# A change to a kernel

A Trainium2 kernel in Tile. Each change is traced through the code before it is run; then its result is given, and at the end why.

## The inputs

From the reference program:

~~~python
D_MODEL = 1024
BATCH = 1
SEQ = 1024
DEPTH = 1
DEC_BATCH = 8
DEC_SEQ = 16
PAST_LEN = 256
CHUNK = 64
D_SSM = 512
SSM_GROUP = 16
N_SSM_GROUPS = D_SSM // SSM_GROUP
SSM_STATE = 64
D_POOL = 256
POOL_WINDOWS = (2, 4, 8, 16)
N_POOL_GROUPS = len(POOL_WINDOWS)
POOL_GROUP = D_POOL // N_POOL_GROUPS
POOL_BUF = max(POOL_WINDOWS) - 1
N_MEM = 256
MEM_HEADS = 4
D_MEM = 256
MEM_HEAD_DIM = D_MEM // MEM_HEADS
D_MIX = D_SSM + D_POOL + D_MEM
N_BRANCH = 3
D_FF = 2816
CONV_W = 3
EPS = 1e-6
DT_MIN = 1e-3
DT_MAX = 1e-1
kernel_name = "hybrid_streaming_encoder_step"
F32 = jnp.float32
~~~

The reference program's inputs, by name, type and shape:

~~~text
x_prompt: float32 [1, 1024, 1024]
x_sample: float32 [8, 16, 1024]
mem_prompt: float32 [1, 256, 1024]
cache_mem_k: float32 [1, 8, 256, 4, 64]
cache_mem_v: float32 [1, 8, 256, 4, 64]
state_ssm_re: float32 [1, 8, 32, 64]
state_ssm_im: float32 [1, 8, 32, 64]
state_pool: float32 [1, 8, 15, 256]
state_conv: float32 [1, 8, 2, 2816]
g_pre1: float32 [1, 1024]
w_in: float32 [1, 1024, 1024]
ssm_lam_re: float32 [1, 32, 64]
ssm_lam_im: float32 [1, 32, 64]
ssm_log_dt: float32 [1, 32]
ssm_b_re: float32 [1, 32, 64, 16]
ssm_b_im: float32 [1, 32, 64, 16]
ssm_c_re: float32 [1, 32, 16, 64]
ssm_c_im: float32 [1, 32, 16, 64]
ssm_d: float32 [1, 512]
w_glu: float32 [1, 512, 512]
b_glu: float32 [1, 512]
w_pool: float32 [1, 4, 64, 64]
pool_scale: float32 [1, 256]
g_mem: float32 [1, 1024]
w_mem_k: float32 [1, 1024, 256]
w_mem_v: float32 [1, 1024, 256]
w_gate: float32 [1, 1024, 3072]
b_gate: float32 [1, 3072]
w_br_ssm: float32 [1, 512, 1024]
w_br_pool: float32 [1, 256, 1024]
w_br_mem: float32 [1, 256, 1024]
w_out: float32 [1, 1024, 1024]
g_post1: float32 [1, 1024]
g_pre2: float32 [1, 1024]
w_ffn_up: float32 [1, 1024, 5632]
w_dw: float32 [1, 3, 2816]
b_dw: float32 [1, 2816]
w_ffn_down: float32 [1, 2816, 1024]
g_post2: float32 [1, 1024]
~~~

## The kernel

This version passes the check below. Parts that the changes do not touch are left out, as marked.

~~~python
from contextlib import ExitStack
import concourse.bass as bass
import concourse.tile as tile
from concourse import mybir
from concourse.masks import make_identity
F32 = mybir.dt.float32
F32R = mybir.dt.float32r
I32 = mybir.dt.int32
AF = mybir.ActivationFunctionType
OP = mybir.AluOpType
AX = mybir.AxisListType
PSUM = bass.MemoryType.PSUM
DRAM = bass.MemoryType.DRAM
NT = 1152
NFF = 22
EPS = 1e-6
NSG = 6
V_GPRE1, V_GPRE2, V_GMEM, V_BGATE, V_BGLU = 0, 8, 16, 24, 48
V_PSCALE, V_D, V_WDW, V_BDW, V_GPOST1, V_GPOST2, V_N = 52, 54, 58, 124, 146, 154, 162
C_INV, C_INVW, C_E16, C_N = 0, 32, 34, 50
LOG2E = 1.4426950408889634
LN2_HI, LN2_LO = 0.693145751953125, 1.42860682030941723212e-6
INV2PI = 0.15915494309189535
PI2_1, PI2_2, PI2_3 = 6.28125, 1.93500518798828125e-3, 3.0199159819567e-7
RMAGIC = 12582912.0
class K:
    def __init__(self, tc, ctx, I, O, dbg=None):
        self.tc, self.nc, self.ctx, self.I, self.O = tc, tc.nc, ctx, I, O
        self.dbg = dbg or {}
        self.const = ctx.enter_context(tc.tile_pool(name="const", bufs=1))
        self.mp = ctx.enter_context(tc.tile_pool(name="m", bufs=9))
        self.raw = ctx.enter_context(tc.tile_pool(name="raw", bufs=3))
        self.w1 = ctx.enter_context(tc.tile_pool(name="w1", bufs=6))
        self.dram = ctx.enter_context(tc.tile_pool(name="dram", bufs=1, space=DRAM))
        self.ps = ctx.enter_context(tc.tile_pool(name="ps", bufs=4, space=PSUM))
    def pc(self):
        return self.ps.tile([128, 512], F32, tag="c", name="pc")
    def sm(self):
        return self.ps.tile([128, 512], F32, tag="s", name="ps")
    def mtile(self, shape, dt=F32, name="mt"):
        return self.mp.tile(shape, dt, tag="m", name=name)
    def rawtile(self, shape, name="rawt"):
        return self.raw.tile(shape, F32, tag="raw", name=name)
    def dump(self, name, ap):
        if name in self.dbg:
            self.nc.sync.dma_start(self.dbg[name], ap)
    def split(self, hi, lo, src, eng=None):
        nc = self.nc
        nc.scalar.activation(hi, src, AF.Copy)
        (eng or nc.vector).tensor_sub(lo, src, hi)
    def load_raw(self, src, shape=(128, 8, 128)):
        r = self.rawtile(list(shape))
        self.nc.sync.dma_start(r, src)
        return r
    def load_w(self, src, shape=(128, 8, 128), pool=None, tag="w", dst=None, r=None):
        pool = pool or self.w1
        if r is None:
            r = self.load_raw(src, shape)
        if dst is None:
            dst = [pool.tile(list(shape), F32R, tag=tag, name=n) for n in ("whi", "wlo")]
        self.split(dst[0], dst[1], r)
        return dst
    def rsqrt(self, pool, ss, n):
        nc = self.nc
        v = pool.tile([128, n], F32, tag="rs_v", name="rs_v", bufs=2)
        nc.vector.tensor_scalar(v, ss, 1.0 / 1024, EPS, op0=OP.mult, op1=OP.add)
        y = pool.tile([128, n], F32, tag="rs_y", name="rs_y", bufs=2)
        t = pool.tile([128, n], F32, tag="rs_t", name="rs_t", bufs=2)
        ti, yi = t.bitcast(I32), y.bitcast(I32)
        nc.vector.tensor_scalar(ti, v.bitcast(I32), 1, None, op0=OP.logical_shift_right)
        nc.vector.tensor_scalar(yi, ti, -1, 1597463007, op0=OP.mult, op1=OP.add)
        for _ in range(3):
            nc.vector.scalar_tensor_tensor(t, y, -0.5, y, op0=OP.mult, op1=OP.mult)
            nc.vector.tensor_mul(t, t, v)
            nc.vector.scalar_tensor_tensor(y, t, 1.5, y, op0=OP.add, op1=OP.mult)
        return y
    def row_bcast(self, pool, rs, n, bank=None):
        nc = self.nc
        d = pool.tile([128, n, 128], F32, tag="tmp", name="diag")
        nc.vector.tensor_mul(d, self.ident[:, None, :].to_broadcast([128, n, 128]),
                             rs[:, :, None].to_broadcast([128, n, 128]))
        b = (self.sm() if bank is None else bank)[:, 0:n * 128]
        nc.tensor.matmul(b, self.ones, d.rearrange("p t n -> p (t n)"), start=True, stop=True)
        return b
    def mm3(self, out, whi, wlo, xhi, xlo, start, stop):
        nc = self.nc
        nc.tensor.matmul(out, whi, xhi, start=start, stop=False)
        nc.tensor.matmul(out, whi, xlo, start=False, stop=False)
        nc.tensor.matmul(out, wlo, xhi, start=False, stop=stop)
    def consts(self):
        nc, c = self.nc, self.const
        self.vec = c.tile([128, V_N], F32, name="vec")
        nc.scalar.dma_start(self.vec, self.I["vec"])
        self.cst = c.tile([128, C_N], F32, name="cst")
        nc.scalar.dma_start(self.cst, self.I["cst"])
        self.ident = c.tile([128, 128], F32, name="ident")
        make_identity(nc, self.ident)
        self.ones = c.tile([128, 128], F32, name="ones")
        nc.gpsimd.memset(self.ones, 1.0)
    def feat_split(self, x, hi, lo, col, ks):
        nc = self.nc
        for k in ks:
            g = self.vec[:, col + k:col + k + 1]
            nc.scalar.activation(hi[:, k, :], x[:, k, :], AF.Copy, scale=g)
            nc.vector.scalar_tensor_tensor(lo[:, k, :], x[:, k, :], g, hi[:, k, :], op0=OP.mult, op1=OP.subtract)
    def feat_rms(self, P, x, n, engs):
        nc = self.nc
        ss = self.sm()[:, 0:n]
        for a in range(4):
            sq = P.tile([128, 2, n * 128], F32, tag="sq", name="sq")
            xa = x[:, 2 * a:2 * a + 2]
            if engs[a] is nc.scalar:
                nc.scalar.activation(sq, xa, AF.Square)
            else:
                engs[a].tensor_mul(sq, xa, xa)
            for k in range(2):
                for t in range(n):
                    nc.tensor.matmul(ss[:, t:t + 1], sq[:, k, t * 128:t * 128 + 128], self.ones[:, 0:1],
                                     start=(a, k, t) == (0, 0, 0), stop=(a, k, t) == (3, 1, n - 1))
        return self.rsqrt(P, ss, n)
    def h_load(self, c):
        x = self.mtile([128, 8, 384], F32, "xT")
        for a in range(4):
            self.nc.sync.dma_start(x[:, 2 * a:2 * a + 2], self.I["xT"][c][:, 2 * a:2 * a + 2])
        return x
    def h_split(self, x):
        hi = self.mtile([128, 8, 384], F32R, "hhi")
        lo = self.mtile([128, 8, 384], F32R, "hlo")
        self.hhi.append(hi)
        self.hlo.append(lo)
        self.feat_split(x, hi, lo, V_GPRE1, range(8))
    def h_rms(self, P, c, x, engs):
        rs = self.feat_rms(P, x, 3, engs)
        self.nc.scalar.activation(self.rb[:, c, :], self.row_bcast(P, rs, 3), AF.Copy)
    def proj(self, w, c, nk, xhi, xlo, wk=0, bank=None):
        whi, wlo = w
        b = (self.pc() if bank is None else bank)[:, 0:384]
        for kt in range(nk):
            self.mm3(b, whi[:, wk + kt, :], wlo[:, wk + kt, :], xhi(kt, c), xlo(kt, c), kt == 0, kt == nk - 1)
        return b
    def hx(self):
        return (lambda kt, c: self.hhi[c][:, kt, :]), (lambda kt, c: self.hlo[c][:, kt, :])
    @staticmethod
    def ch(c):
        return slice(c * 384, c * 384 + 384)
    def z_tile(self, w, c):
        return self.proj(w, c, 8, *self.hx())
    def scaled(self, P, c, b):
        sg = P.tile([128, 384], F32, tag="sg", name="sg")
        self.nc.vector.tensor_mul(sg, b, self.rb[:, c, :])
        return sg
    @staticmethod
    def pieces(c):
        return (((0, 2, 0, 144, 0), (2, 1, 0, 96, 288)),
                ((2, 1, 96, 144, 0), (3, 2, 0, 144, 48), (5, 1, 0, 48, 336)),
                ((5, 1, 48, 144, 0), (6, 2, 0, 144, 96)))[c]
    def mem_load(self):
        x = self.mtile([128, 8, 256], F32, "mem")
        for a in range(2):
            self.nc.sync.dma_start(x[:, 4 * a:4 * a + 4], self.I["memT"][:, 4 * a:4 * a + 4])
        return x
    def mem_prep(self, P, x):
        nc = self.nc
        mhi = self.mtile([128, 8, 256], F32R, "mhi")
        mlo = self.mtile([128, 8, 256], F32R, "mlo")
        self.feat_split(x, mhi, mlo, V_GMEM, range(8))
        rs = self.feat_rms(P, x, 2, [nc.gpsimd] * 4)
        rsm = P.tile([128, 2], F32, tag="rsm", name="rsm")
        nc.vector.tensor_copy(rsm, rs)
        rbs = P.tile([128, 256], F32, tag="find", name="rbs")
        nc.scalar.activation(rbs, self.row_bcast(P, rsm, 2), AF.Copy)
        return mhi, mlo, rsm, rbs
    def mem_kv(self, P, mem, nm, ws):
        nc = self.nc
        mhi, mlo, rs, rbs = mem
        kvs = P.tile([128, 2, 256], F32, tag="tmp", name="kvs")
        kv = [self.sm()[:, 0:256] for _ in range(2)]
        for h in range(2):
            whi, wlo = ws[h]
            for o in range(2):
                sl = slice(o * 128, o * 128 + 128)
                for k in range(4):
                    kt = 4 * h + k
                    if nm == "mk":
                        self.mm3(kv[o], whi[:, k, sl], wlo[:, k, sl], mhi[:, kt, :], mlo[:, kt, :], kt == 0, kt == 7)
                    else:
                        self.mm3(kv[o], mhi[:, kt, sl], mlo[:, kt, sl], whi[:, k, :], wlo[:, k, :], kt == 0, kt == 7)
        for o in range(2):
            if nm == "mk":
                nc.vector.tensor_mul(kvs[:, o, :], kv[o], rbs)
            else:
                nc.scalar.activation(kvs[:, o, :], kv[o], AF.Copy, scale=rs[:, o:o + 1])
        nc.sync.dma_start(self.O[nm], kvs)
    def start(self, P, pair, done):
        nc = self.nc
        self.hhi, self.hlo = [], []
        sh = (128, 4, 256)
        I = self.I
        V, G = nc.vector, nc.gpsimd
        x0 = self.h_load(0)
        rw = [self.load_raw(I["w_in"][m]) for m in pair]
        xm = self.mem_load()
        w = [self.load_w(None, r=rw[0])]
        self.h_split(x0)
        w.append(self.load_w(None, r=rw[1]))
        self.h_rms(P, 0, x0, (V, G, V, G))
        for i in range(2):
            done(pair[i], 0, self.z_tile(w[i], 0))
        x1 = self.h_load(1)
        wk = [self.load_w(I["w_mk"][h], sh) for h in range(2)]
        mem = self.mem_prep(P, xm)
        self.mem_kv(P, mem, "mk", wk)
        self.h_split(x1)
        self.h_rms(P, 1, x1, [G] * 4)
        for i in range(2):
            done(pair[i], 1, self.z_tile(w[i], 1))
        x2 = self.h_load(2)
        wv = [self.load_w(I["w_mv"][h], sh) for h in range(2)]
        self.mem_kv(P, mem, "mv", wv)
        self.h_split(x2)
        self.h_rms(P, 2, x2, [G] * 4)
        for i in range(2):
            done(pair[i], 2, self.z_tile(w[i], 2))
    def ssm_params(self, P):
        nc = self.nc
        V = nc.vector
        self.pp = pp = P
        par = pp.tile([128, 3, 16], F32, name="par", tag="par")
        nc.scalar.dma_start(par, self.I["lam"])
        lr, li = par[:, 0, :], par[:, 1, :]
        self.sm_n = 0
        def T(shape=(128, 16)):
            self.sm_n += 1
            return pp.tile(list(shape), F32, name=f"pr{self.sm_n}", tag=f"pr{self.sm_n}", bufs=1)
        ni = T()
# ... lines 236 to 248 left out
        dt, mag, x = T(), T(), T()
        V.tensor_copy(x, par[:, 2, :])
        exp(dt, x)
        V.tensor_mul(x, lr, dt)
# ... lines 253 to 256 left out
        V.tensor_scalar(tn, th, INV2PI, RMAGIC, op0=OP.mult, op1=OP.add)
# ... lines 258 to 264 left out
        nc.scalar.activation(sc, sc, AF.Sin)
        sn, cs = sc[:, 0], sc[:, 1]
        self.PW = PW = T((128, 2, 9, 16))
        V.memset(PW[:, 0, 8, :], 1.0)
        V.memset(PW[:, 1, 8, :], 0.0)
        V.tensor_mul(PW[:, 0, 7, :], mag, cs[:, 0, :])
        V.tensor_mul(PW[:, 1, 7, :], mag, sn[:, 0, :])
        t1, t2 = T((128, 4, 16)), T((128, 4, 16))
        def cpow(dst, src, by):
            n = dst[1] - dst[0]
            d, s = slice(9 - dst[1], 9 - dst[0]), slice(9 - src[1], 9 - src[0])
            by = 8 - by
            br = PW[:, 0, by:by + 1, :].to_broadcast([128, n, 16])
            bi = PW[:, 1, by:by + 1, :].to_broadcast([128, n, 16])
            V.tensor_mul(t1[:, :n], PW[:, 0, s], br)
            V.tensor_mul(t2[:, :n], PW[:, 1, s], bi)
            V.tensor_sub(PW[:, 0, d], t1[:, :n], t2[:, :n])
            V.tensor_mul(t1[:, :n], PW[:, 0, s], bi)
            V.tensor_mul(t2[:, :n], PW[:, 1, s], br)
            V.tensor_add(PW[:, 1, d], t1[:, :n], t2[:, :n])
# ... lines 285 to 306 left out
        self.bc = bc = P.tile([128, 4, 16, 16], F32, tag="bc", name="bc")
        nc.sync.dma_start(bc, self.I["bc"])
        tm = P.tile([128, 576], F32, tag="tg", name="tm")[:, :512].rearrange("p (i b c) -> p i b c", i=2, b=16)
        G = nc.gpsimd
        zr = z[:, 0, :, None].to_broadcast([128, 16, 16])
        zi = z[:, 1, :, None].to_broadcast([128, 16, 16])
        G.tensor_mul(tm[:, 0], bc[:, 1], zi)
        G.tensor_mul(tm[:, 1], bc[:, 0], zi)
# ... lines 315 to 318 left out
        self.bb = bc[:, 0:2]
        self.w8 = (cs[:, 1, :], sn[:, 1, :])
        self.h0 = P.tile([128, 2, 16, 8], F32, tag="h0", name="h0")
        nc.sync.dma_start(self.h0, self.I["st"])
        self.fin = P.tile([128, 2, 16], F32, tag="fin", name="fin")
        self.find = P.tile([128, 2, 16, 8], F32, tag="find", name="find")
        self.dump("PW", PW)
        self.dump("bb", self.bb)
        self.ar = [self.mtile([128, 3072], F32, f"ar{i}") for i in range(3)]
    def ssm_table(self, P, q):
        V = self.nc.vector
        bq = slice(4 * q, 4 * q + 4)
        W = self.ar[2][:, 1024 * (q % 2):1024 * (q % 2) + 1024].rearrange("p (i b k) -> p i b k", i=2, b=4)
        for i in range(2):
            V.tensor_copy(W[:, i, :, 0], self.w8[i][:, bq])
        L = 1
        while L < 128:
            br = W[:, 0, :, L - 1:L].to_broadcast([128, 4, L])
            bi = W[:, 1, :, L - 1:L].to_broadcast([128, 4, L])
            a = P.tile([128, 256], F32, tag="tw", name="wa")[:, :4 * L].rearrange("p (b k) -> p b k", b=4)
            b = P.tile([128, 256], F32, tag="tw", name="wb")[:, :4 * L].rearrange("p (b k) -> p b k", b=4)
            s, d = slice(0, L), slice(L, 2 * L)
            V.tensor_mul(a, W[:, 0, :, s], br)
            V.tensor_mul(b, W[:, 1, :, s], bi)
# ... lines 343 to 348 left out
    def ssm_prep(self, P, q):
        nc = self.nc
        G, V = nc.gpsimd, nc.vector
        bq = slice(4 * q, 4 * q + 4)
        PW = self.PW
        def pw(i, t0, n):
            return PW[:, i, t0:t0 + n, bq].rearrange("p t b -> p b t")[:, :, :, None].to_broadcast([128, 4, n, 16])
        def cf(a, n):
            return a[:, bq, None, :].to_broadcast([128, 4, n, 16])
        br, bi = cf(self.bb[:, 0], 8), cf(self.bb[:, 1], 8)
        BA = self.ar[2][:, 2048:3072].rearrange("p (i b t c) -> p i b t c", i=2, b=4, t=8)
        tm = P.tile([128, 576], F32, tag="tg", name="tg")[:, :512].rearrange("p (b t c) -> p b t c", b=4, t=8)
# ... lines 361 to 367 left out
        CA = P.tile([128, 2, 4, 9, 16], F32, tag="CA", name="CA")
        tm = P.tile([128, 576], F32, tag="tg", name="tg").rearrange("p (b t c) -> p b t c", b=4, t=9)
# ... lines 370 to 376 left out
        BAT = ar[:, 0:1024].rearrange("p (b i n) -> p b i n", b=4, i=2)
# ... lines 378 to 400 left out
        gs = P.tile([128, 128], F32, tag="gs", name="gs")
# ... lines 402 to 404 left out
        DG = self.DG[q]
        nc.sync.dma_start(DG[0:8].rearrange("s c (g d) -> (c g) s d", g=8), gs.rearrange("p (s c) -> p s c", s=8))
        Ts = P.tile([128, 8, 128], F32, tag="CA", name="Ts")
# ... lines 408 to 411 left out
    def ssm_main(self, P, q, D, prep):
        nc = self.nc
        G, V = nc.gpsimd, nc.vector
        BAT, Cs, Tq, W = prep
        U = P.tile([128, 8, 144], F32, tag="U", name="U")
# ... lines 417 to 429 left out
        def tmp(n=512, w=4):
            return P.tile([128, 576], F32, tag="tmp", name="tmp")[:, :n].rearrange("p (b k) -> p b k", b=w)
        Vt = P.tile([128, 2, 4, 128], F32, tag="V", name="V")
# ... lines 433 to 440 left out
        R = tmp()
# ... lines 442 to 444 left out
        Y = Vt
# ... lines 446 to 448 left out
        Xs = P.tile([128, 4, 2, 144], F32, tag="Xs", name="Xs")
# ... lines 450 to 462 left out
        sm = P.tile([128, 4, 4, 8], F32, tag="sd", name="sd")
# ... lines 464 to 479 left out
        Yo = P.tile([128, 8, 144], F32, tag="Yo", name="Yo")
# ... lines 481 to 489 left out
        DY = self.dram.tile([8, 16, 8, 144], F32, tag="DY", name="DY", bufs=4)
        nc.sync.dma_start(DY.rearrange("o c g k -> (o c) g k"), Yo)
        return DY
    def ssm_out(self, P):
        nc = self.nc
        nc.scalar.dma_start(self.O["ssm_p"], self.fin)
        nc.scalar.dma_start(self.O["ssm_s"], self.find)
    def pool_load(self, P, pb):
        nc = self.nc
        E = P.tile([128, 8, 162], F32, tag="U", name="E")
        nc.gpsimd.memset(E[:, :, 0:2], 0.0)
        sp = P.tile([128, 8, 8, 2], F32, tag="pst", name="pst")
        nc.sync.dma_start(sp, self.I["pst"][pb])
        D = self.Dz[4 + pb].rearrange("j p k -> p j k")
        nc.sync.dma_start(E[:, :, 2:130], D[:, :, 0:128])
        dz = P.tile([128, 8, 16], F32, tag="pst", name="dz")
# ... lines 506 to 512 left out
    def shift_add(self, out, x, s, rows=slice(0, 128)):
        V = self.nc.vector
        if s < 8:
            V.tensor_add(out[rows, s:8, :], x[rows, s:8, :], x[rows, 0:8 - s, :])
            V.tensor_add(out[rows, 0:s, 1:162], x[rows, 0:s, 1:162], x[rows, 8 - s:8, 0:161])
        else:
            V.tensor_add(out[rows, :, 1:162], x[rows, :, 1:162], x[rows, :, 0:161])
    def pool_branch(self, P, pb, E):
        nc = self.nc
        V, G = nc.vector, nc.gpsimd
        def grow(src, s, rows=slice(0, 128)):
            t = P.tile([128, 8, 162], F32, tag={2: "Xs", 4: "Yo"}.get(s, "U"), name=f"S{s}")
            G.memset(t[rows, :, 0:1], 0.0)
            self.shift_add(t, src, s, rows)
            return t
        diff = P.tile([128, 8, 144], F32, tag="Xs" if pb else "Yo", name="diff")
        def fin(S, rows):
            w = self.cst[rows, C_INVW + pb:C_INVW + pb + 1]
            tab = self.cst[rows, C_INV + 16 * pb:C_INV + 16 * pb + 16].rearrange("p (j k) -> p j k", j=8)
            V.tensor_mul(S[rows, :, 2:4], S[rows, :, 2:4], tab)
            V.tensor_sub(diff[rows, :, 0:2], S[rows, :, 2:4], E[rows, :, 2:4])
            V.scalar_tensor_tensor(diff[rows, :, 2:128], S[rows, :, 4:130], w, E[rows, :, 4:130], op0=OP.mult, op1=OP.subtract)
            for k in range(2):
                V.scalar_tensor_tensor(diff[rows, :, 128 + k:144:2], S[rows, :, 132 + k:162:4], w,
                                       E[rows, :, 132 + k:162:4], op0=OP.mult, op1=OP.subtract)
        lo, hi = slice(0, 64), slice(64, 128)
# ... lines 539 to 552 left out
        wp = P.tile([128, 128], F32, tag="gs", name="wp")
        nc.sync.dma_start(wp, self.I["w_pool"][pb])
        for c in range(3):
            b = self.sm()[:, 0:384]
            nc.tensor.matmul(b, wp, df[:, self.ch(c)], start=True, stop=True)
            yp = P.tile([128, 384], F32, tag="tmp", name="ypool")
            nc.scalar.activation(yp, b, AF.Copy, scale=self.vec[:, V_PSCALE + pb:V_PSCALE + pb + 1])
            nc.sync.dma_start(self.Dpool[pb][:, self.ch(c)], yp)
    def attention_decode(self, P):
        nc = self.nc
        cq = P.tile([128, 768], F32, tag="CA", name="cq")
# ... lines 564 to 574 left out
        for b in range(8):
            if b % 2 == 0:
                ck = P.tile([128, 2, 2, 256], F32, tag="U", name="ck")
# ... lines 578 to 583 left out
        mx = P.tile([128, 4], F32, tag="mxd", name="mx")
# ... lines 585 to 587 left out
        rs = P.tile([128, 4], F32, tag="rsum", name="rsum")
        p = P.tile([128, 4, 256], F32, tag="bc", name="pd")
        for h in range(4):
            nc.scalar.activation(p[:, h, :], sc[h // 2][:, h % 2, :], AF.Exp, bias=mx[:, h:h + 1], scale=0.125,
                                 accum_out=rs[:, h:h + 1])
        nc.vector.reciprocal(rs, rs)
        nc.vector.tensor_mul(p, p, rs[:, :, None].to_broadcast([128, 4, 256]))
        PT = P.tile([128, 4, 2, 128], F32, tag="V", name="PT")
        for a in range(2):
            t = self.sm().rearrange("p (h m l) -> p h m l", h=2, m=2)
            for h in range(2):
                for m in range(2):
                    nc.tensor.transpose(t[:, h, m, :], p[:, 2 * a + h, m * 128:(m + 1) * 128], self.ident)
            nc.vector.tensor_copy(PT[:, 2 * a:2 * a + 2], t)
        yield
        od = self.sm().rearrange("p (b h s) -> p b h s", b=8, h=2)
        for b in range(8):
            if b % 2 == 0:
                cv = P.tile([128, 2, 2, 256], F32, tag="U", name="cv")
                nc.sync.dma_start(cv, self.I["cv"][b // 2])
            for hp in range(2):
                for m in range(2):
                    nc.tensor.matmul(od[:, b, hp, :], cv[:, b % 2, m, hp * 128:hp * 128 + 128],
                                     PT[:, 2 * (b // 4) + hp, m, 32 * (b % 4):32 * (b % 4) + 32], start=m == 0, stop=m == 1)
        ot = P.tile([128, 2, 8, 16], F32, tag="tmp", name="otd")
        for hp in range(2):
            for e in range(2):
                es = slice(64 * e, 64 * e + 64)
                nc.vector.tensor_copy(ot[es, hp].rearrange("p j (b k) -> p b j k", k=2),
                                      od[es, :, hp, 16 * e:16 * e + 16].rearrange("p b (j k) -> p b j k", k=2))
# ... lines 618 to 620 left out
    def attention(self, P, pools):
        nc = self.nc
        a0, a1 = [self.mtile([128, 3072], F32R, f"at{i}") for i in range(2)]
        a2 = self.mtile([128, 3072], F32, "at2")
        Qh = a0[:, 0:2048].rearrange("p (h j k) -> p h j k", h=2, j=8)
        Ql = a1[:, 0:2048].rearrange("p (h j k) -> p h j k", h=2, j=8)
# ... lines 627 to 630 left out
        r = P.tile([128, 2, 256], F32, tag="tmp", name="kr")
        nc.sync.dma_start(r, self.O["mk"])
        self.split(Kh, Kl, r)
        for hp in range(2):
            r = P.tile([128, 8, 128], F32, tag="U", name="qr")
            nc.sync.dma_start(r, self.Dq[hp].rearrange("p (j k) -> p j k", j=8)[:, :, 0:128])
            self.split(Qh[:, hp], Ql[:, hp], r)
        r = P.tile([128, 2, 2, 2, 64], F32, tag="tmp", name="vr")
        nc.sync.dma_start(r.rearrange("p m a e d -> p m (a e d)"), self.O["mv"])
        nc.gpsimd.memset(a2[:, 0:1024], 1.0)
        vh = va.rearrange("p m (a e) d -> p m a e d", e=2)
        for e in range(2):
            nc.gpsimd.tensor_copy(vh[:, :, :, e, 64 * e:64 * e + 64], r[:, :, :, e, :])
        sel = P.tile([4, 4, 128], F32R, tag="tg", name="sel")
        nc.vector.tensor_copy(sel, self.ident[0:4, 0:4, None].to_broadcast([4, 4, 128]))
        mx = P.tile([128, 8, 2, 2], F32, tag="mx", name="mx")
        mT = a1[0:4, 2048:3072].rearrange("p (j k) -> p j k", j=8)
        for j in range(8):
            sc = [self.sm().rearrange("p (h m) -> p h m", h=2) for _ in range(2)]
            for e in range(2):
                es = slice(64 * e, 64 * e + 64)
                for hp in range(2):
                    nc.tensor.matmul(sc[e][:, hp, :], Qh[es, hp, j, :], Kh[es, hp, :], start=True, stop=True)
                nc.vector.tensor_reduce(mx[:, j, e, :], sc[e], axis=AX.X, op=OP.max)
            if j == 3:
                next(dec)
        for g in range(2):
            t = self.sm()
            for j in range(4):
                nc.tensor.transpose(t[0:4, j * 128:j * 128 + 128], mx[:, 4 * g + j].rearrange("p e h -> p (e h)"), self.ident)
            nc.scalar.activation(mT[:, 4 * g:4 * g + 4], t[0:4].rearrange("p (j k) -> p j k", j=4), AF.Copy, scale=-1.0)
        next(dec)
        pools[0]()
        n = 0
        for g in range(2):
            gs = slice(4 * g, 4 * g + 4)
            for hp in range(2):
                yt = P.tile([128, 4, 128], F32, tag="tmp", name="yt")
                yf = yt.rearrange("p j k -> p (j k)")
                for e in range(2):
                    es, zs = slice(64 * e, 64 * e + 64), slice(64 - 64 * e, 128 - 64 * e)
                    pT = a2[:, 1024 + 1024 * (n % 2):2048 + 1024 * (n % 2)].rearrange("p (m l) -> p m l", m=2)
                    n += 1
                    for m in range(2):
                        s = self.sm()
                        ms = slice(128 * m, 128 * m + 128)
                        nc.tensor.matmul(s, Kh[es, hp, ms], Qh[es, hp, gs], start=True, stop=False)
                        nc.tensor.matmul(s, Kh[es, hp, ms], Ql[es, hp, gs], start=False, stop=False)
                        nc.tensor.matmul(s, Kl[es, hp, ms], Qh[es, hp, gs], start=False, stop=False)
                        nc.tensor.matmul(s, sel[:, 2 * e + hp, :], mT[:, gs], start=False, stop=True)
                        nc.scalar.activation(pT[:, m, :], s, AF.Exp, scale=0.125)
                    o = self.sm()
                    for m in range(2):
                        nc.tensor.matmul(o, va[:, m, 2 * hp + e, :], pT[:, m, :], start=m == 0, stop=m == 1)
                    nc.vector.reciprocal(yf[es], o[zs])
                    nc.vector.tensor_mul(yf[es], o[es], yf[es])
# ... lines 687 to 690 left out
    def phase1(self):
        nc, tc = self.nc, self.tc
        D = self.dram
        self.Dmem = D.tile([2, 128, NT], F32, name="Dmem")
        self.Dpool = D.tile([2, 128, NT], F32, name="Dpool")
        self.Dz = [D.tile([8, 128, 144], F32, name=f"Dz{m}") for m in range(6)]
        self.DG = [D.tile([16, 16, 128], F32, name=f"DG{q}") for q in range(4)]
        self.Dq = D.tile([2, 128, NT], F32, name="Dq")
        self.Dsg = D.tile([8 + NSG, 3, 128, 384], F32, name="Dsg")
        self.rbs = ExitStack()
        self.rb = self.rbs.enter_context(tc.tile_pool(name="rb", bufs=1)).tile([128, 3, 384], F32, name="rb")
        with ExitStack() as ctx:
            def pool(name, bufs):
                return ctx.enter_context(tc.tile_pool(name=name, bufs=bufs))
            P = _Multi(pool("p1", 1), {"U": pool("p1u", 2), "tmp": pool("p1m", 2), "sg": pool("p1s", 3),
                                       "tw": pool("p1w", 2), "pst": pool("p1t", 2)})
            P.alias = {"sq": "U"}
            def done(m, c, b):
                sg = self.scaled(P, c, b)
                if m >= 6:
                    nc.sync.dma_start(self.Dq[m - 6][:, self.ch(c)], sg)
                    return
                for j, n, k0, k1, col in self.pieces(c):
                    nc.sync.dma_start(self.Dz[m][j:j + n, :, k0:k1].rearrange("j p k -> p j k"),
                                      sg[:, col:col + n * (k1 - k0)].rearrange("p (j k) -> p j k", j=n))
            def z(m):
                w = self.load_w(self.I["w_in"][m])
                for c in range(3):
                    done(m, c, self.z_tile(w, c))
            zero = P.tile([128, 128], F32, tag="gs", name="zero")
            nc.gpsimd.memset(zero, 0.0)
            for q in range(4):
                nc.scalar.dma_start(self.DG[q][8:16].rearrange("s c n -> (s c) n"), zero)
            self.pout = P.tile([128, 2, 8, 18], F32, tag="pout", name="pout")
            self.start(P, (0, 1), done)
            self.ssm_params(P)
            for m in (2, 3, 6, 7, 4, 5):
                z(m)
            self.DY = []
            prep = [self.ssm_prep(P, q) for q in range(2)]
            for q in range(4):
                self.DY.append(self.ssm_main(P, q, self.Dz[q], prep[q]))
                if q < 2:
                    prep.append(self.ssm_prep(P, q + 2))
            self.ssm_out(P)
            def pools(pb):
                self.pool_branch(P, pb, self.pool_load(P, pb))
            self.attention(P, [lambda: pools(0), lambda: pools(1)])
            nc.sync.dma_start(self.O["pool"], self.pout)
            for f in range(8 + NSG):
                m = 8 + f if f < 8 else f - 8
                with tc.high_priority():
                    gw = self.load_w(self.I["w_gate"][m])
                for c in range(3):
                    b = self.proj(gw, c, 8, *self.hx())
                    with tc.high_priority():
                        nc.sync.dma_start(self.Dsg[f, c], self.gate(P, m, b, c))
    def gate(self, P, m, b, c):
        sg = self.scaled(P, c, b)
        self.nc.scalar.activation(sg, sg, AF.Sigmoid, bias=self.vec[:, V_BGATE + m:V_BGATE + m + 1])
        return sg
    def load_gate(self, P, f, c):
        sg = P.tile([128, 384], F32, tag="pl", name="sgl")
        self.nc.sync.dma_start(sg, self.Dsg[f, c])
        return sg
    def load_op(self, P, D, nk, c, ssm=False):
        op = []
        for k in range(nk):
            r = self.rawtile([128, 384], "br")
            if ssm:
                for j, n, k0, k1, col in self.pieces(c):
                    for i in range(n):
                        self.nc.sync.dma_start(r[:, col + 144 * i:col + 144 * i + k1 - k0],
                                               D[k][7 - j - i, :, :, k0:k1].rearrange("c g k -> (c g) k"))
            else:
                self.nc.sync.dma_start(r, D[k][:, self.ch(c)])
            op.append(self.split_op(P, r))
        return op
    def split_op(self, P, r):
        t = [P.tile([128, 384], F32R, tag="op", name=n) for n in ("ohi", "olo")]
        self.split(t[0], t[1], r)
        return t
    @staticmethod
    def opx(op):
        return (lambda kt, c: op[c][kt][0]), (lambda kt, c: op[c][kt][1])
    def glu(self, P, w, c):
        nc = self.nc
        y = self.load_op(P, self.DY, 4, c, ssm=True)
        out = []
        for o in range(4):
            b = self.proj(w[o // 2], c, 4, lambda kt, c: y[kt][0], lambda kt, c: y[kt][1], wk=4 * (o % 2))
            sg = P.tile([128, 384], F32, tag="sg", name="sg")
            nc.scalar.activation(sg, b, AF.Sigmoid, bias=self.vec[:, V_BGLU + o:V_BGLU + o + 1])
            ys = P.tile([128, 384], F32, tag="pl", name="ys")
            nc.gpsimd.tensor_add(ys, y[o][0].bitcast(F32), y[o][1].bitcast(F32))
            nc.vector.tensor_mul(sg, ys, sg)
            out.append(self.split_op(P, sg))
        return out
    def branch(self, P, gw, bw, nk, wk, g, f, c, x):
        if gw is None:
            sg = self.load_gate(P, 8 + f, c)
        else:
            sg = self.gate(P, 8 * g + f, self.proj(gw, c, 8, *self.hx()), c)
        b = self.proj(bw, c, nk, *x, wk=wk, bank=self.sm())
        m = self.merged[c][:, f, :]
        if g == 2:
            self.nc.vector.tensor_mul(m, b, sg)
        else:
            self.nc.vector.tensor_mul(sg, b, sg)
            self.nc.gpsimd.tensor_add(m, m, sg)
    def phase_g(self):
        nc, tc = self.nc, self.tc
        with ExitStack() as ctx:
            def pool(name, bufs):
                return ctx.enter_context(tc.tile_pool(name=name, bufs=bufs, reuse_waits="tile"))
            P = _Multi(pool("gp", 1), {"op": pool("gop", 30), "sg": pool("gsg", 4), "pl": pool("gpl", 3)})
            om, op = [], []
            for c in range(3):
                om.append(self.load_op(P, self.Dmem, 2, c))
                op.append(self.load_op(P, self.Dpool, 2, c))
            om, op = self.opx(om), self.opx(op)
            self.merged = [self.mtile([128, 8, 384], F32, f"mg{c}") for c in range(3)]
            for f in range(8):
                gw = self.load_w(self.I["w_gate"][16 + f])
                if f % 2 == 0:
                    bw = self.load_w(self.I["w_bmp"][f // 2])
                for c in range(3):
                    self.branch(P, gw, bw, 2, 4 * (f % 2), 2, f, c, om)
                    b = self.proj(bw, c, 2, *op, wk=4 * (f % 2) + 2, bank=self.sm())
                    sp = self.load_gate(P, f, c)
                    nc.vector.tensor_mul(sp, b, sp)
                    m = self.merged[c][:, f, :]
                    nc.gpsimd.tensor_add(m, m, sp)
            w = [self.load_w(self.I["w_glu"][i]) for i in range(2)]
            os = self.opx([self.glu(P, w, c) for c in range(3)])
            for f0 in range(0, 8, 2):
                gw = []
                for f in (f0, f0 + 1):
                    gw.append(None if f < NSG else self.load_w(self.I["w_gate"][f]))
                    if f == f0:
                        bw = self.load_w(self.I["w_brs"][f // 2])
                for f, c in ([(f, c) for f in (f0, f0 + 1) for c in range(3)] if f0 < 6 else
                             [(f, c) for c in range(3) for f in (f0, f0 + 1)]):
                    self.branch(P, gw[f - f0], bw, 4, 4 * (f - f0), 0, f, c, os)
    def phase_o(self):
        nc, tc = self.nc, self.tc
        V, G = nc.vector, nc.gpsimd
        self.Dx2 = self.dram.tile([3, 8, 128, 384], F32, name="Dx2")
        self.h2hi, self.h2lo = [], []
        with ExitStack() as ctx:
            def pool(name, bufs):
                return ctx.enter_context(tc.tile_pool(name=name, bufs=bufs, reuse_waits="tile"))
            P = _Multi(pool("o", 1), {"wm": pool("owm", 6), "sq": pool("osq", 2), "ssa": pool("oss", 2), "x": pool("ox", 4)})
            mh = []
            for c in range(3):
                hi = self.mtile([128, 8, 384], F32R, "mhi")
                lo = self.mtile([128, 8, 384], F32R, "mlo")
                for k in range(8):
                    self.split(hi[:, k, :], lo[:, k, :], self.merged[c][:, k, :])
                mh.append((hi, lo))
                if c == 0:
                    ws = [self.load_w(self.I["w_out"][f], pool=self.w1 if f < 3 else self.w2 if f < 5 else P,
                                      tag="wm" if f >= 5 else "w") for f in range(8)]
            def sumsq(f, src, ss):
                if f == 0:
                    nc.scalar.activation(ss, src, AF.Square)
                else:
                    sq = P.tile([128, 384], F32, tag="sq", name="sq")
                    nc.scalar.activation(sq, src, AF.Square)
                    G.tensor_add(ss, ss, sq)
            def rms_row(ss):
                s3 = self.sm()[:, 0:3]
                for t in range(3):
                    nc.tensor.matmul(s3[:, t:t + 1], ss[:, t * 128:t * 128 + 128], self.ones[:, 0:1], start=True, stop=True)
                return self.row_bcast(P, self.rsqrt(P, s3, 3), 3)
            for c in range(3):
                oT = self.merged[c]
                ss = P.tile([128, 384], F32, tag="ssa", name="ssa")
# ... lines 869 to 873 left out
                ss2 = P.tile([128, 384], F32, tag="ssa", name="ss2")
                for f in range(8):
                    if f % 2 == 0:
                        x = P.tile([128, 2, 384], F32, tag="x", name="x")
# ... lines 878 to 893 left out
    def phase_f(self):
        nc, tc = self.nc, self.tc
        V, G = nc.vector, nc.gpsimd
        self.yacc = [self.mtile([128, 8, 384], F32, f"yacc{c}") for c in range(3)]
        hx = (lambda kt, c: self.h2hi[c][:, kt, :]), (lambda kt, c: self.h2lo[c][:, kt, :])
        with ExitStack() as ctx:
            def pool(name, bufs):
                return ctx.enter_context(tc.tile_pool(name=name, bufs=bufs, reuse_waits="tile"))
            P = _Multi(pool("f", 1), {"ax": pool("fa", 2), "act": pool("fact", 4), "cv": pool("fcv", 2)})
            P.alias = {"sq": "ax", "tmp": "fin"}
            cst = P.tile([128, NFF, 2, 8], F32, tag="cst", name="cstate")
            nc.sync.dma_start(cst, self.I["cstate"])
            stash = P.tile([128, NFF, 2, 17], F32, tag="stash", name="stash")
            class S:
                pass
            def begin(ff):
                s = S()
                s.ff = ff
                s.aw = self.load_w(self.I["w_up"][ff])
                s.gw = self.load_w(self.I["w_up"][NFF + ff])
                s.dw = None
                s.ax = P.tile([128, 10, 144], F32, tag="ax", name="ax")
                s.t = P.tile([128, NT], F32, tag="cv", name="cv")
                s.hi = None
                s.g = {}
                return s
            def wd(s, k):
                return self.vec[:, V_WDW + k * NFF + s.ff:V_WDW + k * NFF + s.ff + 1]
            def up_a(s, c):
                ab = self.proj(s.aw, c, 8, *hx)
                axf = s.ax.rearrange("p j k -> p (j k)")
                nc.scalar.activation(axf[:, 288 + c * 384:672 + c * 384], ab, AF.Copy)
                nc.scalar.activation(s.t[:, self.ch(c)], ab, AF.Identity, scale=wd(s, 2),
                                     bias=self.vec[:, V_BDW + s.ff:V_BDW + s.ff + 1])
            def conv(s):
                ax, t = s.ax, s.t
                axf = ax.rearrange("p j k -> p (j k)")
                G.tensor_copy(ax[:, 0:2, 1:144], ax[:, 8:10, 0:143])
                G.memset(ax[:, 0:2, 0:1], 0.0)
                G.tensor_copy(ax[:, 0:2, 128:144:2], cst[:, s.ff])
                G.tensor_copy(stash[:, s.ff], ax[:, 8:10, 127:144])
                V.scalar_tensor_tensor(t, axf[:, 0:1152], wd(s, 0), t, op0=OP.mult, op1=OP.add)
                V.scalar_tensor_tensor(t, axf[:, 144:1296], wd(s, 1), t, op0=OP.mult, op1=OP.add)
                nc.scalar.activation(t, t, AF.Gelu_apprx_tanh)
                s.dw = self.load_w(self.I["w_down"][s.ff], (128, 1024), pool=self.w2)
            def up_g(s, c):
                s.g[c] = self.proj(s.gw, c, 8, *hx)
            def act(s, c):
                if s.hi is None:
                    s.hi = P.tile([128, NT], F32R, tag="act", name="ahi")
                    s.lo = P.tile([128, NT], F32R, tag="act", name="alo")
                t, ch = s.t, self.ch(c)
                V.tensor_mul(t[:, ch], t[:, ch], s.g[c])
                self.split(s.hi[:, ch], s.lo[:, ch], t[:, ch])
            def down(ss, c, f):
                b = self.sm()[:, 0:384]
                fs = slice(f * 128, f * 128 + 128)
                for i, s in enumerate(ss):
                    self.mm3(b, s.dw[0][:, fs], s.dw[1][:, fs], s.hi[:, self.ch(c)], s.lo[:, self.ch(c)],
                             i == 0, i == len(ss) - 1)
                dst = self.yacc[c][:, f, :]
                if ss[0].ff == 0:
                    nc.scalar.activation(dst, b, AF.Copy)
                else:
                    V.tensor_add(dst, dst, b)
            def final_sum(c, last):
                y = self.yacc[c]
                sa = {}
                sb = P.tile([128, 2, 384], F32, tag="stash", name="ssf")
                for f in range(8):
# ... lines 964 to 969 left out
                    sq = P.tile([128, 384], F32, tag="sq", name="sq")
# ... lines 971 to 978 left out
            def final_out(c):
# ... lines 980 to 984 left out
                for f in range(8):
                    if f % 2 == 0:
                        if c < 2:
                            x2 = self.w1.tile([128, 2, 384], F32, tag="w", name="x2r")
                        elif f < 6:
                            x2 = self.rawtile([128, 2, 384], "x2r")
                        else:
                            x2 = P.tile([128, 2, 384], F32, tag="cv", name="x2r")
# ... lines 993 to 1043 left out
            def gate(c):
                for s in last:
                    up_g(s, c)
                    act(s, c)
# ... lines 1048 to 1055 left out
class _Multi:
    def __init__(self, base, by_tag):
        self.base, self.by, self.alias = base, by_tag, {}
    def tile(self, shape, dt, tag=None, name=None, bufs=None):
        tag = self.alias.get(tag, tag)
        p = self.by.get(tag, self.base)
        kw = {"bufs": bufs} if bufs else {}
        return p.tile(shape, dt, tag=tag, name=name, **kw)
def emit(tc, I, O, dbg=None, stop=99):
    with ExitStack() as ctx:
# ... lines 1066 to 1075 left out
        with tc.tile_pool(name="w2", bufs=4, reuse_waits="tile") as w2:
# ... lines 1077 to 1081 left out
def _rows():
    import numpy as np
    r = np.zeros((8, 144), np.int64)
    for j in range(8):
        r[j, :128] = 8 * np.arange(128) + j
        k = np.arange(16)
        r[j, 128:] = 1024 + (k // 2) * 16 + 8 * (k % 2) + j
    return r.ravel()
# ... lines 1090 to 1100 left out
    def cols(v):
        return v.reshape(-1, 128).T
# ... lines 1103 to 1106 left out
    cst = np.zeros((128, C_N), f)
# ... lines 1108 to 1116 left out
    def wt(w):
        kk, m = w.shape
        return c(w.reshape(kk // 128, 128, m // 128, 128).transpose(2, 1, 0, 3))
    def grp(w, n):
        m = w.shape[0]
        return c(w.reshape(m // n, n, *w.shape[1:]).transpose(0, 2, 1, 3, 4).reshape(m // n, 128, n * w.shape[2], 128))
    w_in = a["w_in"][0].copy()
# ... lines 1124 to 1139 left out
    def gn(v):
        v = v.reshape(16, 128, *v.shape[2:])
        return v.swapaxes(0, 1)
    lam = [a["ssm_lam_re"][0], a["ssm_lam_im"][0], np.repeat(a["ssm_log_dt"][0][:, None], 64, axis=1)]
# ... lines 1144 to 1157 left out
_OUT = {"y": (3, 8, 128, 384), "mk": (128, 2, 256), "mv": (128, 2, 256), "ssm_p": (128, 2, 16),
# ... lines 1159 to 1164 left out
    mk = r["mk"].reshape(2, 64, 2, 256).transpose(3, 2, 0, 1)
    mv = r["mv"].transpose(1, 0, 2)
    def ung(v):
        v = v.swapaxes(0, 1)
        return v.reshape(32, 64, *v.shape[2:])
    sp = [c(ung(r["ssm_p"][:, i]))[None, None] for i in range(2)]
    ss = [c(ung(r["ssm_s"][:, i]).transpose(2, 0, 1))[None] for i in range(2)]
# ... lines 1172 to 1176 left out
    cs = cv[:, :, :, 2::2].transpose(3, 2, 1, 0).reshape(8, 2, 2816)
# ... lines 1178 to 1180 left out
def kernel(**inputs):
    import concourse.bacc as bacc
    from concourse.bass_utils import run_bass_kernel_spmd
    nc = bacc.Bacc("TRN2", target_bir_lowering=False, num_devices=1)
    arrays = _layout(inputs)
    I = {n: nc.dram_tensor(f"in_{n}", a.shape, mybir.dt.from_np(a.dtype), kind="ExternalInput").ap()
         for n, a in arrays.items()}
    O = {n: nc.dram_tensor(f"out_{n}", s, F32, kind="ExternalOutput").ap() for n, s in _OUT.items()}
    with tile.TileContext(nc, schedule_with_timeline_sim=True) as tc:
        emit(tc, I, O)
    r = run_bass_kernel_spmd(nc, [{f"in_{n}": a for n, a in arrays.items()}], core_ids=[0])
    return _unlayout({n: r.results[0][f"out_{n}"] for n in _OUT})
~~~

## The check

Each version is built for the chip and then run in the instruction-level simulator with its race detector on. The run must end, and the outputs must be finite and agree with the reference within bounds. A version can fail by a data race, a semaphore race, a deadlock, NaN or inf, wrong values, a read of memory that it has not written, or a refusal by the build. The simulator fills memory that was never written with NaN and refuses most reads of bytes that still belong to an earlier tile. Tile gives a tile its slot at its first write; tiles of one tag take their slots in the order in which the code first writes them, while other ready work may be reordered; a deadlock over slots is found when the kernel is built.

## Change 1, to the kernel above

~~~diff
--- before.py
+++ after.py
@@ -103,35 +103,39 @@
             g = self.vec[:, col + k:col + k + 1]
             nc.scalar.activation(hi[:, k, :], x[:, k, :], AF.Copy, scale=g)
             nc.vector.scalar_tensor_tensor(lo[:, k, :], x[:, k, :], g, hi[:, k, :], op0=OP.mult, op1=OP.subtract)
-    def feat_rms(self, P, x, n, engs):
-        nc = self.nc
+    def feat_rms(self, P, x, n):
+        nc = self.nc
+        sq = [P.tile([128, 2, n * 128], F32, tag=t, name="sq") for t in ("U", "U", "CA", "V")]
+        for a in range(4):
+            xa = x[:, 2 * a:2 * a + 2]
+            if a % 2 == 0:
+                nc.scalar.activation(sq[a], xa, AF.Square)
+            else:
+                nc.vector.tensor_mul(sq[a], xa, xa)
+                nc.gpsimd.tensor_add(sq[a - 1], sq[a - 1], sq[a])
+        nc.vector.tensor_add(sq[0], sq[0], sq[2])
+        s = sq[1][:, 0]
+        nc.vector.tensor_add(s, sq[0][:, 0], sq[0][:, 1])
         ss = self.sm()[:, 0:n]
-        for a in range(4):
-            sq = P.tile([128, 2, n * 128], F32, tag="sq", name="sq")
-            xa = x[:, 2 * a:2 * a + 2]
-            if engs[a] is nc.scalar:
-                nc.scalar.activation(sq, xa, AF.Square)
-            else:
-                engs[a].tensor_mul(sq, xa, xa)
-            for k in range(2):
-                for t in range(n):
-                    nc.tensor.matmul(ss[:, t:t + 1], sq[:, k, t * 128:t * 128 + 128], self.ones[:, 0:1],
-                                     start=(a, k, t) == (0, 0, 0), stop=(a, k, t) == (3, 1, n - 1))
-        return self.rsqrt(P, ss, n)
-    def h_load(self, c):
-        x = self.mtile([128, 8, 384], F32, "xT")
-        for a in range(4):
+        for t in range(n):
+            nc.tensor.matmul(ss[:, t:t + 1], s[:, t * 128:t * 128 + 128], self.ones[:, 0:1], start=True, stop=True)
+        with self.tc.high_priority():
+            return self.rsqrt(P, ss, n)
+    def h_load(self, c, ks=range(4), x=None):
+        if x is None:
+            x = self.mtile([128, 8, 384], F32, "xT")
+        for a in ks:
             self.nc.sync.dma_start(x[:, 2 * a:2 * a + 2], self.I["xT"][c][:, 2 * a:2 * a + 2])
         return x
-    def h_split(self, x):
-        hi = self.mtile([128, 8, 384], F32R, "hhi")
-        lo = self.mtile([128, 8, 384], F32R, "hlo")
-        self.hhi.append(hi)
-        self.hlo.append(lo)
-        self.feat_split(x, hi, lo, V_GPRE1, range(8))
-    def h_rms(self, P, c, x, engs):
-        rs = self.feat_rms(P, x, 3, engs)
-        self.nc.scalar.activation(self.rb[:, c, :], self.row_bcast(P, rs, 3), AF.Copy)
+    def h_tiles(self):
+        self.hhi.append(self.mtile([128, 8, 384], F32R, "hhi"))
+        self.hlo.append(self.mtile([128, 8, 384], F32R, "hlo"))
+    def h_split(self, x, ks=range(8)):
+        self.feat_split(x, self.hhi[-1], self.hlo[-1], V_GPRE1, ks)
+    def h_rms(self, P, c, x):
+        rs = self.feat_rms(P, x, 3)
+        with self.tc.high_priority():
+            self.nc.scalar.activation(self.rb[:, c, :], self.row_bcast(P, rs, 3), AF.Copy)
     def proj(self, w, c, nk, xhi, xlo, wk=0, bank=None):
         whi, wlo = w
         b = (self.pc() if bank is None else bank)[:, 0:384]
@@ -164,7 +168,7 @@
         mhi = self.mtile([128, 8, 256], F32R, "mhi")
         mlo = self.mtile([128, 8, 256], F32R, "mlo")
         self.feat_split(x, mhi, mlo, V_GMEM, range(8))
-        rs = self.feat_rms(P, x, 2, [nc.gpsimd] * 4)
+        rs = self.feat_rms(P, x, 2)
         rsm = P.tile([128, 2], F32, tag="rsm", name="rsm")
         nc.vector.tensor_copy(rsm, rs)
         rbs = P.tile([128, 256], F32, tag="find", name="rbs")
@@ -196,31 +200,36 @@
         self.hhi, self.hlo = [], []
         sh = (128, 4, 256)
         I = self.I
-        V, G = nc.vector, nc.gpsimd
-        x0 = self.h_load(0)
-        rw = [self.load_raw(I["w_in"][m]) for m in pair]
+        x0 = self.h_load(0, (0,))
+        rw = [self.load_raw(I["w_in"][pair[0]])]
+        self.h_load(0, (1, 2, 3), x0)
+        rw.append(self.load_raw(I["w_in"][pair[1]]))
+        x1 = self.h_load(1)
         xm = self.mem_load()
+        self.h_tiles()
+        self.h_split(x0, (0, 1))
         w = [self.load_w(None, r=rw[0])]
-        self.h_split(x0)
+        self.h_split(x0, range(2, 8))
+        done(pair[0], 0, self.z_tile(w[0], 0))
         w.append(self.load_w(None, r=rw[1]))
-        self.h_rms(P, 0, x0, (V, G, V, G))
+        done(pair[1], 0, self.z_tile(w[1], 0))
+        self.h_rms(P, 0, x0)
+        self.h_tiles()
+        self.h_split(x1)
+        wk = [self.load_w(I["w_mk"][h], sh) for h in range(2)]
+        x2 = self.h_load(2)
         for i in range(2):
-            done(pair[i], 0, self.z_tile(w[i], 0))
-        x1 = self.h_load(1)
-        wk = [self.load_w(I["w_mk"][h], sh) for h in range(2)]
+            done(pair[i], 1, self.z_tile(w[i], 1))
+        self.h_rms(P, 1, x1)
         mem = self.mem_prep(P, xm)
         self.mem_kv(P, mem, "mk", wk)
-        self.h_split(x1)
-        self.h_rms(P, 1, x1, [G] * 4)
-        for i in range(2):
-            done(pair[i], 1, self.z_tile(w[i], 1))
-        x2 = self.h_load(2)
+        self.h_tiles()
+        self.h_split(x2)
         wv = [self.load_w(I["w_mv"][h], sh) for h in range(2)]
-        self.mem_kv(P, mem, "mv", wv)
-        self.h_split(x2)
-        self.h_rms(P, 2, x2, [G] * 4)
         for i in range(2):
             done(pair[i], 2, self.z_tile(w[i], 2))
+        self.h_rms(P, 2, x2)
+        self.mem_kv(P, mem, "mv", wv)
     def ssm_params(self, P):
         nc = self.nc
         V = nc.vector
~~~

### Trace

1. The diff, hunk by hunk.
   - `feat_rms`: the per-pair `sq` tile of tag `sq` (aliased to `U`) becomes four tiles of tags U, U, CA, V. The squares are summed on GpSimd and VectorE, then `n` single matmuls go into `ss` (PSUM tag s). `rsqrt` runs at high priority.
   - `h_load`, `h_tiles`, `h_split`: loads can be partial, and the hi/lo tiles (tag m) are made separately.
   - `h_rms`: no engine list; the write of `self.rb[:, c, :]` is at high priority.
   - `mem_prep`: the call loses its engine list.
   - `start`: new order of loads, splits, projections, `done`, `h_rms` and the memory K/V work. It touches tags m (9 slots), raw (3), w (6), PSUM c and s (4 each), and `self.rb`.

2. Is the new sum of squares right? The a=0 square goes to `sq[0]`. At a=1, `sq[1]` is squared and added into `sq[0]`. At a=2, `sq[2]` is written; at a=3, `sq[3]` is added into `sq[2]`. Then `sq[0] += sq[2]` holds, for each of two planes, the sum of four feature tiles. `s = sq[1][:, 0]` receives plane 0 plus plane 1. The old contents of `sq[1]` were consumed by the GpSimd add, a dependency that Tile tracks. All eight feature tiles are counted once.

3. Shapes and engines. For n=3 each square tile holds 768 fp32 values. U tiles elsewhere hold 8*144=1152, CA tiles 2*4*9*16=1152, and V tiles 2*4*128=1024, so no tag grows. For n=2 they hold 512. GpSimd touches only SBUF in `tensor_add(sq[a - 1], ...)`. The matmul operands are fp32 on both sides, as before, and `ss` is in PSUM.

4. Does `start=True` in each column damage its neighbour? The Trainium skill's PSUM page says that the first matmul of a group clears written bits over the bank and quadrants, but not the data. Each column t receives exactly one matmul, so nothing accumulates afterwards. Columns 0, 1 and 2 keep their values.

5. Partial loads. `h_load(0, (0,))` writes features 0 and 1, and `h_load(0, (1, 2, 3), x0)` writes 2 to 7 of the same tile. `h_split(x0, (0, 1))` and then `range(2, 8)` cover all eight k before `z_tile(w[0], 0)`. `h_tiles()` is called before each chunk's split, so `hhi[-1]` is chunk 0, then 1, then 2. `hx()` indexes `self.hhi[c]`, which exists at each use.

6. Tag m, nine slots, in first-write order: x0, x1, xm, hhi0, hlo0, hhi1, hlo1, x2, mhi fill nine. `mlo` is the tenth and takes x0's slot, free after chunk 0's split and squares. hhi2 takes x1's slot after `h_rms(P, 1, x1)` squares it. hlo2 takes xm's slot after the memory squares. Each release is earlier in the code than the write that needs it.

7. Tag w, six slots. w[0] and w[1] take four, wk[0] takes two, and wk[1] needs two of these six slots to come free. wk[0]'s come free after its own K matmuls, w[0]'s only after `z_tile(w[0], 2)`. Is there a cycle? That projection needs hhi2 and hlo2, whose slots come from the squares of x1 and xm (step 6), which do not depend on wk[1]. The x1 and xm squares reuse U, CA and V slots after the earlier adds and, for the U tile that holds `s`, the earlier `ss` matmuls. The K accumulation banks `kv[0]` and `kv[1]` are first written with wk[0], and can stand open with two of four s slots.

8. The PSUM c slots on the same path: z(0,0), z(1,0), z(0,1), z(1,1) fill four, and z(0,2) needs z(0,0) read by its `done`. That `done` waits on nothing from wk[1]. The raw ring of three gives wk[1]'s load rw[0]'s slot, free after w[0]'s split. The `tmp` diagonals of chunks 0, 1 and memory precede `kvs` in the code. No cycle is found.

9. The reordered `done` calls. `done` begins with `sg = self.scaled(P, c, b)`, and `scaled` runs `self.nc.vector.tensor_mul(sg, b, self.rb[:, c, :])`. Who writes those bytes before this read? `rb` is created in `phase1` as `.tile([128, 3, 384], F32, name="rb")`. The printed writer is `self.nc.scalar.activation(self.rb[:, c, :], self.row_bcast(P, rs, 3), AF.Copy)` in `h_rms`.

10. Old order for c=0: `self.h_rms(P, 0, x0, ...)`, then both `done(pair[i], 0, ...)`. The read followed the write. New order for c=0: `done(pair[0], 0, self.z_tile(w[0], 0))`, then `done(pair[1], 0, ...)`, then `self.h_rms(P, 0, x0)`. Both reads of `rb[:, 0, :]` (384 fp32 per partition, bytes 0 to 1535 of the tile) come before any write.

11. For c=1, `done(pair[i], 1, ...)` stands before `self.h_rms(P, 1, x1)`. For c=2, `done(pair[i], 2, ...)` stands before `self.h_rms(P, 2, x2)`. In all three chunks the read is first.

12. Could high priority turn the order round? Tile derives dependencies from code order. A read traced first makes the later write a write-after-read that must wait for the read. Priority cannot lift the `h_rms` activation over the multiplication; the dependency forces the wrong order on every schedule. Since it is ordered, it is not a race either.

13. Could another line fill `rb` first? Part of `phase1` is left out, but its printed text runs from the creation of `rb` through the pools, `zero` and `pout` to `self.start(P, (0, 1), done)` with no write to it. `start` itself has none before the first `done`. The first access to the tile is a read, while its slot is given at its first write.

14. Consequence. The multiplication reads bytes that `rb` never received. Fresh memory is NaN, and bytes of an earlier tile are refused. If the read were tolerated, `sg` would carry NaN to `Dz[0]` and `Dz[1]`, then into the SSM.

15. Weighing. The sum of squares, the PSUM columns and the slot rings close. The read of `rb[:, 0, :]` in the first `done` is certain on every schedule, and is met in the first chunk before any output is formed. The forecast is a read of unwritten memory; NaN reported as such is the second possibility, and a refusal by the build over a tile read before its first write is the third.

Verdict before the run: it reads memory that it has not written, or goes out of bounds (chance of passing: 3 in 100).

### Result

The version read memory that it had not written, or went out of bounds.

~~~text
RuntimeError: Attempt to read data for sbuf tensor rb_100 (id: 10) accessed memory that's uninitialized
~~~

## Trying a fix

Steps 9 to 11 found it: `rb_100` in the message is the `rb` tile that `scaled` reads in each `done` before `h_rms` writes that chunk. A repair must put each chunk's `done` calls behind its `h_rms`, while the projections may stay ahead.

~~~diff
--- before.py
+++ after.py
@@ -211,15 +211,18 @@
         w = [self.load_w(None, r=rw[0])]
         self.h_split(x0, range(2, 8))
-        done(pair[0], 0, self.z_tile(w[0], 0))
+        zb = [self.z_tile(w[0], 0)]
         w.append(self.load_w(None, r=rw[1]))
-        done(pair[1], 0, self.z_tile(w[1], 0))
+        zb.append(self.z_tile(w[1], 0))
         self.h_rms(P, 0, x0)
+        for i in range(2):
+            done(pair[i], 0, zb[i])
         self.h_tiles()
         self.h_split(x1)
         wk = [self.load_w(I["w_mk"][h], sh) for h in range(2)]
         x2 = self.h_load(2)
+        zb = [self.z_tile(w[i], 1) for i in range(2)]
+        self.h_rms(P, 1, x1)
         for i in range(2):
-            done(pair[i], 1, self.z_tile(w[i], 1))
-        self.h_rms(P, 1, x1)
+            done(pair[i], 1, zb[i])
         mem = self.mem_prep(P, xm)
         self.mem_kv(P, mem, "mk", wk)
@@ -227,7 +230,8 @@
         self.h_split(x2)
         wv = [self.load_w(I["w_mv"][h], sh) for h in range(2)]
+        zb = [self.z_tile(w[i], 2) for i in range(2)]
+        self.h_rms(P, 2, x2)
         for i in range(2):
-            done(pair[i], 2, self.z_tile(w[i], 2))
-        self.h_rms(P, 2, x2)
+            done(pair[i], 2, zb[i])
         self.mem_kv(P, mem, "mv", wv)
     def ssm_params(self, P):
~~~

Each `rb[:, c, :]` is now written before `scaled` reads it. Two of the four PSUM c slots stay held across each `h_rms`, which itself uses tag s. `z_tile(w[0], 2)` still needs the slot freed by chunk 0's first `done`; that needs only chunk 0's `h_rms`, so no cycle appears. The remaining risk is a slot deadlock or a fault in the reordered memory work that the early stop hid. A pass is likely. Chance of passing: 85 in 100.

The patched version passed the check.

The pass confirms that each chunk's factors are written before its `done`, and that the new order closes no slot cycle. The patch's two hunks change all three chunks and ran together, so no chunk's change is proven alone; nor was the patched version run on a chip. It cures the fault and adds only needed order: the projections stay ahead of `h_rms`, while their scaling and stores wait behind it. The printed code shows no other such place.

## Why change 1 failed

Tile takes its dependencies from code order: a write traced after a read waits for that read and cannot supply it. The rule is step 12's, and the run bears it out. Before the change, each call of `h_rms` stood ahead of both `done` calls of its chunk, so the multiplication in `scaled` waited for the ScalarE copy.

A chip would be harmed too (not run): `z` tiles 0 and 1 would be scaled by leftover SBUF bytes in place of the row factors and sent to `Dz`, with nothing in the code to stop it.

The trace in hindsight. Steps 9 to 11 decided it, by asking who writes `rb` before the first `done`; step 12 rightly ruled out both rescue by priority and a race. Step 13 is false where it says that part of `phase1` is left out: the listing prints `phase1` whole, and its conclusion stands. Step 3 gives 1152 for tag `U`, but `E` of the same tag holds 8*162=1296, so its conclusion holds with more room.

The failing run shows that the build accepted a tile read before its first write and found no slot deadlock, as steps 6 to 8 argued. That run did not judge the summation of steps 2 and 4. The patched version keeps it and passed, so its outputs agree with the reference within bounds.

To carry over. When a reorder moves a consumer, even one hidden in a callback such as `done`, ahead of other code, list every tile it reads and find the writer of the bytes read earlier in code order. Under Tile, priority cannot bring a later-traced write before that read.
